# A change to a kernel

A Trainium2 kernel in Tile. Each change is traced through the code before it is run; then its result is given, and at the end why.

## The inputs

From the reference program:

~~~python
D_MODEL = 2048
BATCH = 1
SEQ = 256
DEPTH = 1
MEM_LEN = 256
ROPE_THETA = 500000.0
EPS = 1e-6
Q_BLOCK = 128
NEG = -1e30
NSA_HEADS = 16
NSA_KV_HEADS = 4
NSA_HPG = NSA_HEADS // NSA_KV_HEADS
NSA_DK = 96
NSA_DV = 64
NSA_ROT = NSA_DK // 4
CMP_BLOCK = 32
CMP_STRIDE = 16
SEL_BLOCK = 64
SEL_TOPK = 16
WINDOW = 512
MLA_HEADS = 16
MLA_NOPE = 64
MLA_ROPE = 32
MLA_DV = 64
MLA_Q_RANK = 512
MLA_KV_RANK = 256
XA_HEADS = 4
XA_DIM = 128
D_FF = 4 * D_MODEL
SPLITS = (NSA_HEADS * NSA_DK,
          NSA_KV_HEADS * NSA_DK, NSA_KV_HEADS * NSA_DV,
          NSA_KV_HEADS * NSA_DK, NSA_KV_HEADS * NSA_DV,
          NSA_KV_HEADS * NSA_DK, NSA_KV_HEADS * NSA_DV,
          NSA_HEADS * 3,
          MLA_Q_RANK, MLA_KV_RANK, MLA_ROPE,
          D_MODEL, D_MODEL)
D_IN = (NSA_HEADS * NSA_DK + 3 * NSA_KV_HEADS * (NSA_DK + NSA_DV) + NSA_HEADS * 3
        + MLA_Q_RANK + MLA_KV_RANK + MLA_ROPE + 2 * D_MODEL)
PLE_DIM = 256
HEAD_DIM = 128
ATTN_HEADS = 8
def setup_inputs(seed=0):
    out = dict(first_inputs(seed))
    for name, value in second_inputs(seed + 1).items():
        if name != "x":
            out[name + "_2"] = value
    return out
def setup_inputs(seed=0):
    import zlib
    import numpy as np
    out = dict(_drawn_inputs(seed))
    spreads = {}
    factors = {'g_mix': 7.244,
     'cmp_pos_k': 8.0,
     'cmp_pos_v': 8.0,
     'mla_g_q': 8.0,
     'mla_g_kv': 8.0,
     'g_xattn': 8.0,
     'g_mem': 8.0,
     'g_mlp': 2.667,
     'q_norm_2': 8.0,
     'k_norm_2': 8.0,
     'g_ret_2': 3.051,
     'g_ple_2': 22.522,
     'b_ple_gate_2': 200.0}
    for name, (base, spread) in spreads.items():
        noise = np.random.default_rng([zlib.crc32(name.encode()), seed]).standard_normal(out[name].shape)
        drawn = base * np.exp(spread * noise) if base else spread * noise
        out[name] = __import__('jax').numpy.asarray(drawn.astype(out[name].dtype))
    for name, factor in factors.items():
        out[name] = (out[name] * factor).astype(out[name].dtype)
    return out
~~~

## The kernel

This version passes the check below. Parts that the changes do not touch are left out, as marked.

~~~python
from contextlib import ExitStack
import numpy as np
import concourse.bass as bass
import concourse.tile as tile
from concourse import mybir
from concourse._compat import with_exitstack
F32 = mybir.dt.float32
F32R = mybir.dt.float32r
BF16 = mybir.dt.bfloat16
AF = mybir.ActivationFunctionType
ALU = mybir.AluOpType
AX = mybir.AxisListType
PSUM = bass.MemoryType.PSUM
T = 256
D = 2048
EPS = 1e-6
NEG = -1e30
NSA_ORDER = dict(q=0, kc=1536, vc=1920, ks=2176, vs=2560, kw=2816, vw=3200, g=3456)
C_MLA = 3504
# ... lines 20 to 23 left out
def _tables():
# ... lines 25 to 27 left out
    def rope(inv):
        ang = np.arange(T, dtype=f)[:, None] * inv.astype(f)[None, :]
        return [tok(np.cos(ang).astype(f)), tok(np.sin(ang).astype(f))]
# ... lines 31 to 58 left out
        self.w, self.row0, self.nkt, self.c, self.n = w, row0, nkt, c, n
        self.raw = None
class Plan:
    def __init__(self):
        self.ev = []
        self.pend = []
    def f(self, fn):
        self.ev.append(("f", fn))
# ... lines 67 to 75 left out
    def defer(self, n, fn):
        self.pend.append((n, fn))
    def flush(self):
        for _, g in self.pend:
            self.f(g)
        self.pend = []
    def merge(self, steps, filler, lead=0.0, frac=1.0):
        total = sum(e[0] == "p" for e in filler)
        done = at = 0
        n = len(steps)
        for i in range(n + 1):
            goal = total if i == n else min(total, (lead + i / n) * total * frac)
            while at < len(filler) and (done < goal or filler[at][0] == "f"):
                if filler[at][0] == "p":
                    done += 1
                self.ev.append(filler[at])
                at += 1
            if i < n:
                self.ev.append(("f", steps[i]))
        self.ev.extend(filler[at:])
def cut(c0, c1):
    n = c1 - c0
    full = n // 512
    rest = n - full * 512
    out = [(c0 + 512 * i, 512) for i in range(full)]
    if rest and rest < 256:
        full -= 1
        out = out[:full]
        a = (512 + rest) // 4 * 2
        out += [(c0 + 512 * full, a), (c0 + 512 * full + a, 512 + rest - a)]
    elif rest:
        out.append((c0 + 512 * full, rest))
    return out
@with_exitstack
def block_kernel(ctx: ExitStack, tc: tile.TileContext, ins, out):
    nc = tc.nc
    PE, ACT, DVE, POOL = nc.tensor, nc.scalar, nc.vector, nc.gpsimd
    R_BUFS, H_BUFS = 3, 4
    def w2(name):
        return ins[name][0]
    const = ctx.enter_context(tc.tile_pool(name="const", bufs=1))
# ... lines 117 to 120 left out
    rawp = ctx.enter_context(tc.tile_pool(name="rawp", bufs=R_BUFS))
    hlp = ctx.enter_context(tc.tile_pool(name="hlp", bufs=H_BUFS))
# ... lines 123 to 125 left out
    def slot(tag, shape, dt=F32):
        return big.tile(shape, dt, tag=tag, name=tag)
    def xpair(s):
        return (slot(f"x{s}h", [128, 16, 256], F32R), slot(f"x{s}l", [128, 16, 256], F32R))
    def t2(shape=(128, 512), dt=F32):
        return t2p.tile(list(shape), dt, tag="t2", name="t2")
    def t4(shape, dt=F32):
        return t4p.tile(list(shape), dt, tag="t4", name="t4")
    def sm(n):
        return smp.tile([128, 8], F32, tag="sm", name="sm")[:, :n]
    def mbank():
        return mp.tile([128, 512], F32, tag="m", name="m")
    tab = const.tile([128, TABLES.shape[1]], F32, name="tab")
    gcol = const.tile([128, N_GAIN], F32, name="gcol")
# ... lines 140 to 153 stand in the diff
        return tab[:, a:a + n]
    ident = tb("ident")
    def gain(name):
        i = GAINS.index(name)
        a = sum(GAIN_K[:i])
        return lambda kt: gcol[:, a + kt:a + kt + 1]
    def rsqrt(dst, ss, dim):
        ACT.activation(out=dst, in_=ss, func=AF.Sqrt, scale=1.0 / dim, bias=eps)
        DVE.reciprocal(out=dst, in_=dst)
    def split(hi, lo, src, g=None):
# ... lines 164 to 166 left out
        else:
            ACT.activation(out=hi, in_=src, func=AF.Copy, scale=g)
            DVE.scalar_tensor_tensor(
                out=lo, in0=src, scalar=g, in1=hi.bitcast(F32), op0=ALU.mult, op1=ALU.subtract)
    def fetch(ch):
        ch.raw = rawp.tile([128, 4, 512], F32, tag="raw", name="raw")
        nc.sync.dma_start(
# ... lines 174 to 184 stand in the diff
        chunks = []
        for e in pieces:
            if not chunks or chunks[-1] is not e[1]:
                chunks.append(e[1])
        assert len(set(map(id, chunks))) == len(chunks)
        st = dict(dma=0, conv=0, freed=0)
        ready = {}
        def dma_to(n):
            while st["dma"] < min(n, len(chunks)):
                fetch(chunks[st["dma"]])
                st["dma"] += 1
        def conv_to(n):
            while st["conv"] < min(n, len(pieces)):
                _, ch, k0, nk, _ = pieces[st["conv"]]
                ready[st["conv"]] = convert(ch, k0, nk)
                st["conv"] += 1
                if k0 + nk == ch.nkt:
                    st["freed"] += 1
                    dma_to(st["freed"] + R_BUFS)
        i = 0
        for e in events:
# ... lines 206 to 212 stand in the diff
                i += 1
    def linear(plan, w, kt_n, c0, c1, x, evac, row0=0, xk0=0, nb=None):
        blocks = nb or cut(c0, c1)
        for b, (c, n) in enumerate(blocks):
            acc = []
# ... lines 218 to 232 stand in the diff
                                PE.matmul(o, lhsT=xh[:, xk0 + kt, ts], rhs=lo[:, j, :n], start=False, stop=False)
                                PE.matmul(o, lhsT=xl[:, xk0 + kt, ts], rhs=hi[:, j, :n], start=False,
                                          stop=(kt == kt_n - 1))
                    plan.piece(ch, k0, nk, fn)
            plan.f(lambda b=b, c=c, n=n, acc=acc: evac(b, c - c0, n, [a[:, :n] for a in acc]))
    def to_T(src, x, kt0, nkt, g=None):
        for j0 in range(0, nkt, 2):
# ... lines 240 to 247 left out
            else:
                for j in range(m):
                    kt = kt0 + j0 + j
                    split(x[0][:, kt, :], x[1][:, kt, :], ps[:, j * 256:j * 256 + 256], g(kt))
    def square_sum(src, acc, junk):
        ACT.activation(out=junk, in_=src, func=AF.Square, accum_out=acc)
    def rope(eng, x1, x2, c1, s1, c2, s2, shape):
# ... lines 255 to 266 left out
        eng.tensor_tensor(out=x2, in0=x2, in1=b, op=ALU.add)
    def bc(ap, shape):
        return ap.to_broadcast(list(shape))
    def attend(units, scale):
        stt = {}
        def scores(u):
            U = units[u]
# ... lines 274 to 283 stand in the diff
            p = t2()
            for i in range(n):
                ACT.activation(out=p[:, i * nk:(i + 1) * nk], in_=ps[:, i * nk:(i + 1) * nk], func=AF.Exp,
                               scale=scale, bias=mx[:, i:i + 1], accum_out=sums[:, i:i + 1])
            stt[u] = (p, sums, nk, n)
        def turn(u):
            p, sums, nk, n = stt[u]
# ... lines 291 to 303 left out
        def values(u):
            U = units[u]
            pt, rs, nk, n = stt.pop(u)
# ... lines 307 to 309 left out
            for i in range(n):
                nb = nk // 128
# ... lines 312 to 315 left out
        steps = []
        for i in range(len(units) + 2):
# ... lines 318 to 323 left out
            if i < len(units):
                steps.append(("scores", i, lambda u=i: scores(u)))
        return steps
    main = Plan()
    S = {}
    x_d, mem_d = ins["x"], ins["mem"]
    rstd0, rq, rkv, rh1, rmem, rmlp = (keep(2) for _ in range(6))
# ... lines 331 to 367 stand in the diff
            self.key = key
        def __getitem__(self, i):
            return S[self.key][i]
    XA, XB = Pair("A"), Pair("B")
    def scaled_copy(dst, src, r):
        ACT.activation(out=dst, in_=src, func=AF.Copy, scale=r)
    def evac_m(b, c, n, ps):
        if b == 0:
            S["zm"] = [t4([128, 1024]) for _ in range(2)]
        for t in range(2):
            scaled_copy(S["zm"][t][:, c:c + n], ps[t], rstd0[:, t:t + 1])
    w_in = w2("w_in")
    linear(pl, w_in, 16, C_MLA, C_GA, XA, evac_m)
    cnt = 0
    for e in pl.ev:
# ... lines 383 to 405 stand in the diff
            rope(POOL, k[:, None, 0:16], k[:, None, 16:32], c[:, None, :], s[:, None, :], c[:, None, :],
                 s[:, None, :], (1, 16))
    def krope_T():
        ps = mbank()
        for t in range(2):
            PE.transpose(ps[0:32, t * 128:t * 128 + 128], S["zm"][t][:, 768:800], ident)
        S["krT"] = slot("bd", [128, 4, 4, 64])[0:32].rearrange("p a b c -> p (a b c)")[:, 0:256]
        DVE.tensor_copy(S["krT"], ps[0:32, 0:256])
    zn = {}
    def evac_z(b, c, n, ps):
        if b == 0:
            for t in range(2):
                zn[t] = slot(("xBh", "xBl")[t], [128, 3504])
# ... lines 419 to 432 stand in the diff
        for t in range(2):
            scaled_copy(S["qm"][:, t, c:c + n], ps[t], rq[:, t:t + 1])
        if b == 2:
            for t in range(2):
                q = S["qm"][:, t, :].rearrange("p (h d) -> p h d", d=96)
                cc = bc(tb("cos_b")[:, None, 16 * t:16 * t + 16], [128, 16, 16])
                sc = bc(tb("sin_b")[:, None, 16 * t:16 * t + 16], [128, 16, 16])
                rope(POOL, q[:, :, 64:80], q[:, :, 80:96], cc, sc, cc, sc, (16, 16))
    def evac_ukv(which):
        def fn(b, c, n, ps):
            if b == 0 and which == 0:
                S["kv"] = slot("Gb", [128, 2, 2, 1024])
            for t in range(2):
                scaled_copy(S["kv"][:, which, t, c:c + n], ps[t], rkv[:, t:t + 1])
# ... lines 447 to 451 left out
    sc96 = 96 ** -0.5
    qT, kT = {}, {}
    def heads_T(dst, src, width, heads):
        for i0 in range(0, heads, 2):
# ... lines 456 to 469 left out
        ps = mbank()
# ... lines 471 to 479 left out
    def tri_units(g, q_of, k_of, v_of, dv, evac_of):
        us = []
        for t, hs in ((0, (0, 1, 2, 3)), (1, (0, 1)), (1, (2, 3))):
            nk = 128 * (t + 1)
            us.append(dict(
                ent=lambda t=t, hs=hs, nk=nk: [
# ... lines 486 to 489 left out
    def mla_evac(g, t, hs):
        def fn(po, rs):
            if "ob" not in S:
                S["ob"] = slot("h1", [128, 2, 1024])
            n = len(hs)
            h = 4 * g + hs[0]
            o = S["ob"][:, t, h * 64:(h + n) * 64].rearrange("p (a b) -> p a b", a=n)
            DVE.tensor_tensor(out=o, in0=po, in1=bc(rs.unsqueeze(2), [128, n, 64]), op=ALU.mult)
        return fn
    units = []
    for g in range(4):
        us = tri_units(
            g, lambda g, i: qT[g][0:96, i, :], lambda g, i: kT[g][0:96, i, :],
# ... lines 503 to 526 stand in the diff
    cmp_sb = const.tile([128, 4, 16], F32, name="kccT")
    def cmp_load():
        a = slot("Gb", [128, 4096])
        S["w1k"] = a[0:96, 0:3072].rearrange("p (i j) -> p i j", j=96)
        S["w2k"] = a[0:96, 3072:3168]
        S["w2v"] = a[0:64, 3168:3232]
        ACT.dma_start(out=S["w1k"], in_=w2("cmp_w1_k").rearrange("(i d) j -> d i j", d=96))
# ... lines 534 to 537 left out
    def cmp_kT():
        S["kcT"] = t4([128, 4, 256])[0:96]
        heads_T(S["kcT"], lambda t, i: zn[t][:, N["kc"] + 96 * i:N["kc"] + 96 * i + 96], 96, 4)
    def cmp_vT():
        S["vcT"] = t4([128, 4, 256])[0:64]
        ps = mbank()
# ... lines 544 to 548 left out
        ACT.activation(out=vv[:, :, 0, :], in_=ps[0:64, :].rearrange("p (a b) -> p a b", a=2), func=AF.Copy)
        DVE.tensor_copy(vv[:, :, 1, :], ps[64:128, :].rearrange("p (a b) -> p a b", a=2))
    def cmp_mm(d, src, pos, wkey, quarter):
        if quarter == 0:
            S["cps"] = mbank()
        i0 = 8 * quarter
# ... lines 555 to 561 stand in the diff
    def gelu2(d, dst):
        x, y = t2([128, 512])[0:d, 0:60], t2([128, 512])[0:d, 0:60]
        DVE.tensor_copy(x, S["cps"][0:d, 0:60])
        DVE.tensor_tensor(out=y, in0=x, in1=x, op=ALU.mult)
        DVE.tensor_scalar(out=y, in0=y, scalar1=0.044715, scalar2=1.0, op0=ALU.mult, op1=ALU.add)
        DVE.tensor_tensor(out=y, in0=y, in1=x, op=ALU.mult)
        ACT.activation(out=y, in_=y, func=AF.Tanh, scale=float(np.sqrt(2.0 / np.pi)))
        DVE.scalar_tensor_tensor(out=dst, in0=y, scalar=1.0, in1=x, op0=ALU.add, op1=ALU.mult)
# ... lines 570 to 574 left out
        ps = mbank()
        PE.matmul(ps[0:96, 0:60], lhsT=S["w2k"], rhs=S["g2k"], start=True, stop=True)
        DVE.memset(cmp_sb, 0.0)
        DVE.tensor_scalar(out=cmp_sb[0:96, :, 0:15], in0=ps[0:96, 0:60].rearrange("p (a b) -> p a b", a=4),
                          scalar1=0.5, scalar2=None, op0=ALU.mult)
# ... lines 580 to 588 left out
        ps = mbank()
# ... lines 590 to 608 left out
        ps = mbank()
# ... lines 610 to 621 left out
        DVE.tensor_reduce(out=mx, in_=s8, axis=AX.X, op=ALU.max)
        POOL.tensor_tensor(out=s8, in0=s8, in1=bc(mx.unsqueeze(2), [128, 8, 16]), op=ALU.subtract)
# ... lines 624 to 627 left out
        DVE.tensor_reduce(out=sums, in_=pc[:, :, :, 0:16].rearrange("p t h c -> p (t h) c"), axis=AX.X, op=ALU.add)
        DVE.tensor_scalar(out=sums, in0=sums, scalar1=1e-30, scalar2=None, op0=ALU.max)
        DVE.reciprocal(out=sums, in_=sums)
        DVE.tensor_tensor(out=sums.rearrange("p (t h) -> p t h", t=2), in0=sums.rearrange("p (t h) -> p t h", t=2),
                          in1=gv[:, :, 4 * g:4 * g + 4, 0], op=ALU.mult)
        S["cs", g] = sums
    def cmp_turn(g):
        ps = mbank()
# ... lines 636 to 642 left out
        ps = mbank()
# ... lines 644 to 652 left out
    def nsa_evac(kind):
        def of(g, t, hs):
            def fn(po, rs):
                n = len(hs)
                h = 4 * g + hs[0]
                DVE.tensor_tensor(out=rs, in0=rs, in1=gv[:, t, h:h + n, 1 + kind], op=ALU.mult)
                o = S["oa"][:, t, h * 64:(h + n) * 64].rearrange("p (a b) -> p a b", a=n)
                tmp = t2()[:, :n * 64].rearrange("p (a b) -> p a b", a=n)
                DVE.tensor_tensor(out=tmp, in0=po, in1=bc(rs.unsqueeze(2), [128, n, 64]), op=ALU.mult)
                POOL.tensor_tensor(out=o, in0=o, in1=tmp, op=ALU.add)
            return fn
        return of
    gates = Plan()
    def evac_gate(which):
        tag = ("Ga", "Gb")[which]
        def fn(b, c, n, ps):
            if b == 0:
                S[tag] = slot(tag, [128, 2, 2048])
            for t in range(2):
                scaled_copy(S[tag][:, t, c:c + n], ps[t], rstd0[:, t:t + 1])
# ... lines 673 to 681 stand in the diff
    steps += [cmp_v2, cmp_v3]
    units = []
    for g in range(4):
        for kind, vo in ((0, N["vs"]), (1, N["vw"])):
            units += tri_units(
# ... lines 687 to 691 left out
    for kind, u, fn in attend(units, sc96):
        g = u // 6
        if u % 6 == 0 and kind == "scores":
            inserted.append(lambda g=g: cmp_scores(g))
        inserted.append(fn)
        if u % 6 == 0 and kind == "turn":
            inserted.append(lambda g=g: cmp_turn(g))
# ... lines 699 to 717 stand in the diff
    def evac_o(which, n):
        tag = ("Ga", "Gb")[which]
        def fn(b, c, w, ps):
            for t in range(2):
                a = t2()
                DVE.tensor_tensor(out=a, in0=ps[t], in1=S[tag][:, t, 512 * n:512 * n + 512], op=ALU.mult)
                if which == 1:
                    mix[n, t] = a
                else:
                    POOL.tensor_tensor(out=mix[n, t], in0=mix[n, t], in1=a, op=ALU.add)
        return fn
    def mixed_T(n):
        if n == 0:
            S["A2"] = xpair("A")
        to_T(lambda t, j: mix[n, t][:, 128 * j:128 * j + 128], S["A2"], 4 * n, 4)
    for n in range(4):
# ... lines 734 to 740 stand in the diff
        for t in range(2):
            h[t] = slot(f"h{t}", [128, 2048])
            nc.sync.dma_start(out=h[t], in_=x_d[128 * t:128 * t + 128, :])
    def acc_h(c, n, ps, scale=None):
        for t in range(2):
            o = h[t][:, c:c + n]
            if scale is None:
                DVE.tensor_tensor(out=o, in0=ps[t], in1=o, op=ALU.add)
            else:
                DVE.scalar_tensor_tensor(out=o, in0=ps[t], scalar=scale[:, t:t + 1], in1=o, op0=ALU.mult, op1=ALU.add)
    def h_stat(n, ss):
        for t in range(2):
            square_sum(h[t][:, 512 * n:512 * n + 512], ss[:, 4 * t + n:4 * t + n + 1], t2())
    def h_rstd(dst, ss):
        a = sm(2)
        DVE.tensor_reduce(out=a, in_=ss.rearrange("p (t n) -> p t n", t=2), axis=AX.X, op=ALU.add)
        rsqrt(dst, a, D)
    def h_T(n, key, sl, g):
# ... lines 759 to 781 stand in the diff
        S["mem"] = slot("Gb", [128, 2, 2048])
        nc.sync.dma_start(out=S["mem"], in_=mem_d.rearrange("(t p) d -> p t d", p=128))
    def mem_stat():
        ss = sm(8)
        for t in range(2):
# ... lines 787 to 793 left out
        for kt in range(2 * i, 2 * i + 2):
# ... lines 795 to 807 left out
    def evac_x(key, r):
        def fn(b, c, n, ps):
            if key == "qx":
                S["xg"] = slot("Gb", [128, 4, 2, 512])
            i = ("qx", "kx", "vx").index(key)
            S[key] = [S["xg"][:, i, t, :] for t in range(2)]
            for t in range(2):
                scaled_copy(S[key][t], ps[t], r[:, t:t + 1])
# ... lines 816 to 819 left out
    main.pend = []
# ... lines 821 to 828 left out
        S[dst] = t4([128, 4, 256])
# ... lines 830 to 832 left out
    ev = kv.ev
# ... lines 834 to 838 left out
    def x_evac(t, hs):
        def fn(po, rs):
            S["ox", t] = S["xg"][:, 3, t, :]
            n = len(hs)
            o = S["ox", t][:, hs[0] * 128:(hs[0] + n) * 128].rearrange("p (a b) -> p a b", a=n)
            DVE.tensor_tensor(out=o, in0=po, in1=bc(rs.unsqueeze(2), [128, n, 128]), op=ALU.mult)
        return fn
    units = []
    for t, hs in ((0, (0, 1)), (1, (0, 1)), (0, (2, 3)), (1, (2, 3))):
        units.append(dict(
            ent=lambda t=t, hs=hs: [(S["qxT"][:, i, t * 128:t * 128 + 128], S["kxT"][:, i, :], 256, False) for i in hs],
# ... lines 850 to 852 left out
    ev = kv.ev
# ... lines 854 to 856 left out
    main.merge([s[2] for s in xs if s[0] != "values"], ev[2:])
    for s in xs:
        if s[0] == "values":
            main.f(s[2])
    def x_oT():
        a = slot("Ga", [128, 2, 4, 256], F32R)
# ... lines 863 to 875 stand in the diff
        def fn(b, c, n, ps):
            for t in range(2):
                r, q = t2(), t2()
                ACT.activation(out=r, in_=ps[t], func=AF.Relu)
                DVE.scalar_tensor_tensor(out=q, in0=ps[t], scalar=0.0, in1=r, op0=ALU.max, op1=ALU.mult)
                hid[t] = q
                hid[j, t] = q
        return fn
    def hid_T(j, sl):
        if j % 4 == 0:
            S["HID"] = xpair(sl)
        src = [hid[j, 0], hid[j, 1]]
        to_T(lambda t, i: src[t][:, 128 * i:128 * i + 128], S["HID"], 4 * (j % 4), 4)
    gfb = {}
    def load_gf():
        gfb[0] = slot("Ga", [128, 2048])
        nc.sync.dma_start(out=gfb[0], in_=ins["g_final"].partition_broadcast(128))
    ssf = keep(8)
# ... lines 894 to 913 stand in the diff
            main.defer(2, lambda j=j: hid_T(j, "A"))
            if j == 12:
                main.f(load_gf)
# ... lines 917 to 927 stand in the diff
            POOL.tensor_scalar(out=h[t], in0=h[t], scalar1=r_a[:, t:t + 1], scalar2=None, op0=ALU.mult)
    def qk_tables():
        for i, nm in enumerate(("q_norm_2", "k_norm_2")):
            g = t2([128, 512])[:, 0:128]
            nc.sync.dma_start(out=g, in_=ins[nm].partition_broadcast(128))
# ... lines 933 to 941 left out
    def evac_z2(b, c, n, ps):
# ... lines 943 to 945 left out
        for t in range(2):
            scaled_copy(z2[t][:, c:c + n], ps[t], r_b[:, t:t + 1])
    def evac_zr(b, c, n, ps):
        if b == 0:
            zr[0] = slot("Ga", [128, 2, 2048])
            zr[1] = slot("Gb", [128, 2, 2048])
# ... lines 952 to 965 stand in the diff
    z2p = Plan()
    linear(z2p, w_in2, 16, 0, 3072, XH3, evac_z2)
    z2p.pend = main.pend
# ... lines 969 to 975 stand in the diff
            n_p += 1
# ... lines 977 to 989 stand in the diff
        k = t4([128, 4, 256])
        heads_T(k, lambda t, i: z2[t][:, 1024 + (4 * g + i) * 128:1024 + (4 * g + i) * 128 + 128], 128, 4)
        qT[g], kT[g] = q, k
    def moba_evac(g, t, hs):
        def fn(po, rs):
            n = len(hs)
            hh = 4 * g + hs[0]
            o = z2[t][:, hh * 128:(hh + n) * 128].rearrange("p (a b) -> p a b", a=n)
            DVE.tensor_tensor(out=o, in0=po, in1=bc(rs.unsqueeze(2), [128, n, 128]), op=ALU.mult)
        return fn
    units = []
# ... lines 1001 to 1023 left out
        ps = mbank()
# ... lines 1025 to 1029 left out
        DVE.scalar_tensor_tensor(out=a[:, 0:256], in0=ps[:, 0:256], scalar=sx, in1=dec[:, 0:256],
                                 op0=ALU.mult, op1=ALU.mult)
        DVE.scalar_tensor_tensor(out=a[:, 256:384], in0=ps[:, 256:384], scalar=sx, in1=dec[:, 0:128],
                                 op0=ALU.mult, op1=ALU.mult)
# ... lines 1034 to 1061 left out
    def b2_oT(which, half):
        if "O2" not in S:
            S["O2"] = xpair("B")
        src = (lambda t: z2[t]) if which == 0 else (lambda t: zr[0][:, t, :])
        g = None
        if which:
            gr = gain("g_ret_2")
            g = lambda kt: gr(kt - 8)
        to_T(lambda t, j: src(t)[:, 512 * half + 128 * j:512 * half + 128 * j + 128], S["O2"], 8 * which + 4 * half, 4, g)
# ... lines 1071 to 1078 left out
    ret_steps = [lambda: ret_prep(0), lambda: ret_scores(0)]
    for hh in range(8):
        if hh == 3:
            ret_steps.append(lambda: ret_prep(1))
        if hh < 7:
            ret_steps.append(lambda hh=hh: ret_scores(hh + 1))
# ... lines 1085 to 1099 stand in the diff
        def fn(b, c, n, ps):
            for t in range(2):
                sg[t] = sg[j, t] = t2()
                ACT.activation(out=sg[j, t], in_=ps[t], func=AF.Silu, scale=rffn[:, t:t + 1])
        return fn
    def evac_up(j):
        def fn(b, c, n, ps):
            for t in range(2):
                q = sg[j, t]
                DVE.scalar_tensor_tensor(out=q, in0=ps[t], scalar=rffn[:, t:t + 1], in1=q, op0=ALU.mult, op1=ALU.mult)
                hid[j, t] = q
# ... lines 1111 to 1121 left out
    for hb, nj in enumerate((4, 4, 3)):
        for j in range(4 * hb, 4 * hb + nj):
            linear(main, w2("w_gate_2"), 16, 0, 0, XH4, evac_gate2(j), nb=[(512 * j, 512)])
            linear(main, w2("w_up_2"), 16, 0, 0, XH4, evac_up(j), nb=[(512 * j, 512)])
            main.defer(2, lambda j=j: hid_T(j, "B"))
        if hb < 2:
            linear(main, w2("w_down_2"), 16, 0, 2048, XHID, lambda b, c, n, ps: acc_h(c, n, ps), row0=2048 * hb)
# ... lines 1129 to 1151 stand in the diff
    "w_in", "cmp_w1_k", "cmp_w2_k", "cmp_w1_v", "cmp_w2_v", "mla_w_uq", "mla_w_uk", "mla_w_uv", "w_o_nsa", "w_o_mla",
    "w_out", "xa_wq", "xa_wkv", "xa_wo", "w_ff1", "w_ff2", "w_in_2", "w_o_2", "w_gate_2", "w_up_2", "w_down_2",
    "w_ple_gate_2", "w_ple_proj_2",
]
def host_layout(inputs):
# ... lines 1157 to 1182 left out
~~~

## The check

Each version is built for the chip and then run in the instruction-level simulator with its race detector on. The run must end, and the outputs must be finite and agree with the reference within bounds. A version can fail by a data race, a semaphore race, a deadlock, NaN or inf, wrong values, a read of memory that it has not written, or a refusal by the build. The simulator fills memory that was never written with NaN and refuses most reads of bytes that still belong to an earlier tile. Tile gives a tile its slot at its first write; tiles of one tag take their slots in the order in which the code first writes them, while other ready work may be reordered; a deadlock over slots is found when the kernel is built.

## Change 1, to the kernel above

~~~diff
--- before.py
+++ after.py
@@ -140,14 +140,14 @@
     posk = const.tile([96, 32], F32, name="posk")
     posv = const.tile([64, 32], F32, name="posv")
     identb = const.tile([128, 128], BF16, name="identb")
-    maskb = const.tile([128, 128], BF16, name="maskb")
+    maskb = const.tile([128, 2, 512], BF16, name="maskb")
     eps = const.tile([128, 1], F32, name="eps")
-    stat = const.tile([128, 160], F32, name="stat")
+    stat = const.tile([128, 192], F32, name="stat")
     stat_at = [0]
     def keep(n):
         a = stat_at[0]
         stat_at[0] += n
-        assert stat_at[0] <= 160
+        assert stat_at[0] <= 192
         return stat[:, a:a + n]
     def tb(name):
         a, n = TAB_AT[name]
@@ -174,11 +174,11 @@
             out=ch.raw[:, :ch.nkt, :ch.n],
             in_=ch.w[ch.row0:ch.row0 + 128 * ch.nkt, ch.c:ch.c + ch.n].rearrange("(k p) n -> p k n", p=128))
     def convert(ch, k0, nk):
-        hi = hlp.tile([128, 2, 512], F32R, tag="hi", name="hi")
-        lo = hlp.tile([128, 2, 512], F32R, tag="lo", name="lo")
+        hi, lo = (hlp.tile([128, 1024], F32R, tag=a, name=a)[:, :nk * ch.n].rearrange("p (k n) -> p k n", n=ch.n)
+                  for a in ("hi", "lo"))
         src = ch.raw[:, k0:k0 + nk, :ch.n]
-        ACT.activation(out=hi[:, :nk, :ch.n], in_=src, func=AF.Copy)
-        DVE.tensor_tensor(out=lo[:, :nk, :ch.n], in0=src, in1=hi[:, :nk, :ch.n].bitcast(F32), op=ALU.subtract)
+        ACT.activation(out=hi, in_=src, func=AF.Copy)
+        DVE.tensor_tensor(out=lo, in0=src, in1=hi.bitcast(F32), op=ALU.subtract)
         return hi, lo
     def run(events):
         pieces = [e for e in events if e[0] == "p"]
@@ -206,7 +206,7 @@
             if e[0] == "f":
                 e[1]()
             elif e[0] == "start":
-                dma_to(R_BUFS)
+                dma_to(e[1])
             else:
                 conv_to(i + 3)
                 e[4](*ready.pop(i))
@@ -218,15 +218,16 @@
             for k in range(0, kt_n, 4):
                 m = min(4, kt_n - k)
                 ch = Chunk(w, row0 + 128 * k, m, c, n)
-                for k0 in range(0, m, 2):
-                    nk = min(2, m - k0)
+                step = 4 if n <= 256 else 2
+                for k0 in range(0, m, step):
+                    nk = min(step, m - k0)
                     def fn(hi, lo, k=k, k0=k0, nk=nk, n=n, acc=acc):
                         if not acc:
                             acc.extend(accp.tile([128, 512], F32, tag="acc", name="acc") for _ in range(2))
                         xh, xl = x[0], x[1]
-                        for j in range(nk):
-                            kt = k + k0 + j
-                            for t in range(2):
+                        for t in range(2):
+                            for j in range(nk):
+                                kt = k + k0 + j
                                 o = acc[t][:, :n]
                                 ts = slice(t * 128, t * 128 + 128)
                                 PE.matmul(o, lhsT=xh[:, xk0 + kt, ts], rhs=hi[:, j, :n], start=(kt == 0), stop=False)
@@ -274,10 +275,11 @@
             ent = U["ent"]()
             nk, n = ent[0][2], len(ent)
             ps = mbank()
-            for i, (lhsT, rhs, _, causal) in enumerate(ent):
-                PE.matmul(ps[:, i * nk:(i + 1) * nk], lhsT=lhsT, rhs=rhs, start=True, stop=not causal)
-                if causal:
-                    PE.matmul(ps[:, (i + 1) * nk - 128:(i + 1) * nk], lhsT=identb, rhs=maskb, start=False, stop=True)
+            causal = ent[0][3]
+            if causal:
+                PE.matmul(ps, lhsT=identb, rhs=maskb[:, nk // 128 - 1, :], start=True, stop=False)
+            for i, (lhsT, rhs, _, _) in enumerate(ent):
+                PE.matmul(ps[:, i * nk:(i + 1) * nk], lhsT=lhsT, rhs=rhs, start=not causal, stop=True)
             mx, sums = sm(n), sm(n)
             DVE.tensor_reduce(out=mx, in_=ps[:, :n * nk].rearrange("p (a b) -> p a b", a=n), axis=AX.X, op=ALU.max)
             DVE.tensor_scalar(out=mx, in0=mx, scalar1=-scale, scalar2=None, op0=ALU.mult)
@@ -331,37 +333,51 @@
     r2mlp = keep(2)
     ss8 = keep(8)
     gsig = keep(96)
+    def load_xt(k0, nk):
+        nc.sync.dma_start(
+            out=S["xT"][:, k0:k0 + nk, :],
+            in_=ins["x_t"][128 * k0:128 * (k0 + nk), :].rearrange("(k p) t -> p k t", p=128))
     def start():
         ACT.dma_start(out=gcol, in_=ins["gain_cols"])
         S["xT"] = slot("Ga", [128, 16, 256])
-        for i in range(4):
-            ACT.dma_start(
-                out=S["xT"][:, 4 * i:4 * i + 4, :],
-                in_=ins["x_t"][512 * i:512 * i + 512, :].rearrange("(k p) t -> p k t", p=128))
+        S["A"] = xpair("A")
+        S["x0"] = slot("Gb", [128, 2, 2048])
+        DVE.memset(eps, EPS)
+        load_xt(0, 2)
+    def start2():
+        load_xt(2, 2)
+    def start3():
+        load_xt(4, 4)
+        load_xt(8, 8)
+    def start4():
+        nc.sync.dma_start(out=S["x0"], in_=x_d.rearrange("(t p) d -> p t d", p=128))
         ACT.dma_start(out=tab, in_=ins["tables"])
         ACT.dma_start(out=posk, in_=ins["pos_k_t"])
         ACT.dma_start(out=posv, in_=ins["pos_v_t"])
-        DVE.memset(eps, EPS)
-        S["x0"] = slot("Gb", [128, 2, 2048])
-    def start2():
-        nc.sync.dma_start(out=S["x0"], in_=x_d.rearrange("(t p) d -> p t d", p=128))
-        S["A"] = xpair("A")
     def x_split(i):
         g = gain("g_mix")
-        for kt in range(4 * i, 4 * i + 4):
+        for kt in range(2 * i, 2 * i + 2):
             split(S["A"][0][:, kt, :], S["A"][1][:, kt, :], S["xT"][:, kt, :], g(kt))
     def x_stat():
         DVE.tensor_copy(identb, ident)
-        DVE.tensor_copy(maskb, tb("mask"))
+        DVE.memset(maskb, 0.0)
+        for i in range(4):
+            DVE.tensor_copy(maskb[:, 0, 128 * i:128 * i + 128], tb("mask"))
+        for i in (1, 3):
+            DVE.tensor_copy(maskb[:, 1, 128 * i:128 * i + 128], tb("mask"))
         ss = sm(2)
         junk = slot("h0", [128, 2048])
         for t in range(2):
             square_sum(S["x0"][:, t, :], ss[:, t:t + 1], junk)
         rsqrt(rstd0, ss, D)
     main.f(start)
-    main.ev.append(("start",))
+    main.ev.append(("start", 1))
     main.f(start2)
     main.f(lambda: x_split(0))
+    main.ev.append(("start", 2))
+    main.f(start3)
+    main.ev.append(("start", 3))
+    main.f(start4)
     pl = Plan()
     class Pair:
         def __init__(self, key):
@@ -383,23 +399,28 @@
         main.ev.append(e)
         if e[0] == "p":
             cnt += 1
-            if cnt in (1, 2, 3):
+            if cnt < 8:
                 main.f(lambda i=cnt: x_split(i))
-            if cnt == 5:
+            if cnt == 9:
                 main.f(x_stat)
-    def mla_stat():
-        ssq, ssk = sm(2), sm(2)
-        for t in range(2):
-            square_sum(S["zm"][t][:, 0:512], ssq[:, t:t + 1], t2())
-            square_sum(S["zm"][t][:, 512:768], ssk[:, t:t + 1], t2()[:, :256])
-        rsqrt(rq, ssq, 512)
-        rsqrt(rkv, ssk, 256)
-        cq = slot("h0", [128, 2, 4, 256], F32R)
-        ck = slot("h1", [128, 2, 2, 256], F32R)
-        S["cq"] = (cq[:, 0], cq[:, 1])
-        S["ckv"] = (ck[:, 0], ck[:, 1])
-        to_T(lambda t, j: S["zm"][t][:, 128 * j:128 * j + 128], S["cq"], 0, 4, gain("mla_g_q"))
-        to_T(lambda t, j: S["zm"][t][:, 512 + 128 * j:640 + 128 * j], S["ckv"], 0, 2, gain("mla_g_kv"))
+    def mla_T(which, j):
+        zm = S["zm"]
+        if which == 0:
+            if j == 0:
+                a = slot("h0", [128, 2, 4, 256], F32R)
+                S["cq"] = (a[:, 0], a[:, 1])
+            to_T(lambda t, i: zm[t][:, 128 * (j + i):128 * (j + i) + 128], S["cq"], j, 2, gain("mla_g_q"))
+        else:
+            a = slot("h1", [128, 2, 2, 256], F32R)
+            S["ckv"] = (a[:, 0], a[:, 1])
+            to_T(lambda t, i: zm[t][:, 512 + 128 * i:640 + 128 * i], S["ckv"], 0, 2, gain("mla_g_kv"))
+    def mla_stat(which):
+        w = (512, 256)[which]
+        ss = sm(2)
+        for t in range(2):
+            square_sum(S["zm"][t][:, 512 * which:512 * which + w], ss[:, t:t + 1], t2()[:, :w])
+        rsqrt((rq, rkv)[which], ss, w)
+    def krope():
         for t in range(2):
             k = S["zm"][t][:, 768:800]
             c, s = tb("cos_b")[:, 16 * t:16 * t + 16], tb("sin_b")[:, 16 * t:16 * t + 16]
@@ -419,14 +440,15 @@
         for t in range(2):
             scaled_copy(zn[t][:, c:c + n], ps[t], rstd0[:, t:t + 1])
     zp = Plan()
-    linear(zp, w_in, 16, 0, C_MLA, XA, evac_z)
+    linear(zp, w_in, 16, 0, C_MLA, XA, evac_z, nb=cut(1536, C_MLA) + cut(0, 1536))
     first = [i for i, e in enumerate(zp.ev) if e[0] == "f"][0] + 1
     z_first, z_rest = zp.ev[:first], zp.ev[first:]
-    main.ev.append(z_first[0])
-    main.f(mla_stat)
-    main.ev.append(z_first[1])
-    main.f(krope_T)
-    main.ev.extend(z_first[2:])
+    main.f(krope)
+    for i, fn in enumerate((lambda: mla_T(0, 0), lambda: mla_T(0, 2), lambda: mla_T(1, 0), lambda: mla_stat(0),
+                            lambda: mla_stat(1), krope_T)):
+        main.ev.append(z_first[i])
+        main.f(fn)
+    main.ev.extend(z_first[6:])
     def evac_uq(b, c, n, ps):
         if b == 0:
             S["qm"] = slot("Ga", [128, 2, 1536])
@@ -503,24 +525,27 @@
             lambda g, i, k: S["kv"][:, 1, k, (4 * g + i) * 64:(4 * g + i) * 64 + 64], 64, mla_evac)
         us[0]["prep"] = lambda g=g: mla_prep(g)
         units += us
-    main.merge([s[2] for s in attend(units, sc96)], z_rest)
     N = NSA_ORDER
-    def nsa_rope():
+    def nsa_rope_k():
         for t in range(2):
             c = tb("cos_a")[:, 12 * t:12 * t + 12]
             s = tb("sin_a")[:, 12 * t:12 * t + 12]
             k = zn[t][:, N["kc"]:N["kc"] + 1920].rearrange("p (a c) -> p a c", c=640)[:, :, 0:384]
             k = k.rearrange("p a (g d) -> p a g d", d=96)
             sh = [128, 3, 4, 12]
-            rope(POOL, k[:, :, :, 0:12], k[:, :, :, 12:24], bc(c[:, None, None, :], sh), bc(s[:, None, None, :], sh),
-                 bc(c[:, None, None, :], sh), bc(s[:, None, None, :], sh), (3, 4, 12))
-        for t in range(2):
-            c = tb("cos_a")[:, 12 * t:12 * t + 12]
-            s = tb("sin_a")[:, 12 * t:12 * t + 12]
+            c, s = bc(c[:, None, None, :], sh), bc(s[:, None, None, :], sh)
+            rope(POOL, k[:, :, :, 0:12], k[:, :, :, 12:24], c, s, c, s, (3, 4, 12))
+    evs = [i for i, e in enumerate(z_rest) if e[0] == "f"]
+    z_rest.insert(evs[2] + 1, ("f", nsa_rope_k))
+    main.merge([s[2] for s in attend(units, sc96)], z_rest)
+    def nsa_rope_q():
+        for t in range(2):
             q = zn[t][:, 0:1536].rearrange("p (h d) -> p h d", d=96)
             sh = [128, 16, 12]
-            rope(POOL, q[:, :, 0:12], q[:, :, 12:24], bc(c[:, None, :], sh), bc(s[:, None, :], sh),
-                 bc(c[:, None, :], sh), bc(s[:, None, :], sh), (16, 12))
+            c = bc(tb("cos_a")[:, None, 12 * t:12 * t + 12], sh)
+            s = bc(tb("sin_a")[:, None, 12 * t:12 * t + 12], sh)
+            rope(POOL, q[:, :, 0:12], q[:, :, 12:24], c, s, c, s, (16, 12))
+    def nsa_gate():
         for t in range(2):
             ACT.activation(out=gsig[:, 48 * t:48 * t + 48], in_=zn[t][:, N["g"]:N["g"] + 48], func=AF.Sigmoid)
     gv = gsig.rearrange("p (t h s) -> p t h s", t=2, s=3)
@@ -555,7 +580,7 @@
         kp = t2([128, 8, 4, 15])[0:d]
         c0, s0 = i0 // 16, i0 % 16
         win = S[src].rearrange("p g (c s) -> p s g c", s=16)[:, s0:s0 + 8, :, c0:c0 + 15]
-        POOL.tensor_tensor(out=kp, in0=win, in1=bc(pos[:, i0:i0 + 8].unsqueeze(2).unsqueeze(3), [d, 8, 4, 15]), op=ALU.add)
+        DVE.tensor_tensor(out=kp, in0=win, in1=bc(pos[:, i0:i0 + 8].unsqueeze(2).unsqueeze(3), [d, 8, 4, 15]), op=ALU.add)
         for i in range(8):
             PE.matmul(S["cps"][0:d, 0:60], lhsT=S[wkey][:, i0 + i, :],
                       rhs=kp[:, i].rearrange("p a b -> p (a b)"), start=(i0 + i == 0), stop=(i0 + i == 31))
@@ -673,9 +698,9 @@
         return fn
     linear(gates, w_in, 16, C_GA, C_GB, XA, evac_gate(0))
     linear(gates, w_in, 16, C_GB, 8400, XA, evac_gate(1))
-    tail = len(gates.ev) - 3
+    tail = len(gates.ev) - 5
     g_body, g_tail = gates.ev[:tail], gates.ev[tail:]
-    steps = [nsa_rope, cmp_load, cmp_kT, cmp_vT]
+    steps = [cmp_load, nsa_rope_q, cmp_kT, nsa_gate, cmp_vT]
     steps += [lambda i=i: cmp_mm(96, "kcT", posk, "w1k", i) for i in range(4)]
     steps += [cmp_k2, cmp_k3]
     steps += [lambda i=i: cmp_mm(64, "vcT", posv, "w1v", i) for i in range(4)]
@@ -699,19 +724,23 @@
         if u % 6 == 1 and kind == "scores":
             inserted.append(lambda g=g: cmp_values(g))
     main.merge(steps + inserted, g_body)
-    def oT(which, key):
+    def oT(which, key, j0):
         if "O" not in S:
             S["O"] = xpair("B")
         src = S[key]
-        to_T(lambda t, j: src[:, t, 128 * j:128 * j + 128], S["O"], 8 * which, 8)
-    main.f(lambda: oT(1, "ob"))
-    main.ev.extend(g_tail)
-    def gate_sig(n):
-        for tag in ("Ga", "Gb"):
-            for t in range(2):
-                a = S[tag][:, t, 512 * n:512 * n + 512]
-                ACT.activation(out=a, in_=a, func=AF.Sigmoid)
-    main.f(lambda: (oT(0, "oa"), gate_sig(0)))
+        to_T(lambda t, j: src[:, t, 128 * (j0 + j):128 * (j0 + j) + 128], S["O"], 8 * which + j0, 4)
+    def gate_sig(which, n):
+        tag = ("Ga", "Gb")[which]
+        for t in range(2):
+            a = S[tag][:, t, 512 * n:512 * n + 512]
+            ACT.activation(out=a, in_=a, func=AF.Sigmoid)
+    for e, fn in zip(g_tail, (lambda: oT(1, "ob", 0), lambda: oT(1, "ob", 4), lambda: oT(0, "oa", 0),
+                              lambda: oT(0, "oa", 4), None)):
+        main.ev.append(e)
+        if fn:
+            main.f(fn)
+    main.defer(1, lambda: gate_sig(1, 0))
+    main.defer(2, lambda: gate_sig(0, 0))
     XO = Pair("O")
     mix = {}
     S_m = {}
@@ -734,7 +763,8 @@
         linear(main, w2("w_o_mla"), 8, 0, 0, XO, evac_o(1, n), xk0=8, nb=[(512 * n, 512)])
         linear(main, w2("w_o_nsa"), 8, 0, 0, XO, evac_o(0, n), xk0=0, nb=[(512 * n, 512)])
         if n < 3:
-            main.f(lambda n=n: gate_sig(n + 1))
+            main.defer(1, lambda n=n: gate_sig(1, n + 1))
+            main.defer(3, lambda n=n: gate_sig(0, n + 1))
         main.defer(2, lambda n=n: mixed_T(n))
     h = {}
     def load_h():
@@ -759,23 +789,20 @@
         if n == 0:
             S[key] = xpair(sl)
         to_T(lambda t, j: h[t][:, 512 * n + 128 * j:512 * n + 128 * j + 128], S[key], 4 * n, 4, g)
-    def after_h(plan, key, sl, gname, dst, lag=2):
-        def make(scale=None):
-            def evac(b, c, n, ps):
-                acc_h(c, n, ps, scale)
-                h_stat(b, ss8)
-                if b == 3:
-                    h_rstd(dst, ss8)
-            return evac
-        return make
-    def linear_h(plan, w, kt_n, x, evac, turn, **kw):
+    def linear_h(plan, w, kt_n, x, acc, turn, stat, fin, lag=(2, 2, 2, 2), slag=(3, 3, 3, 4), **kw):
         for n in range(4):
-            linear(plan, w, kt_n, 0, 0, x, lambda b, c, m, ps, n=n: evac(n, 512 * n, m, ps), nb=[(512 * n, 512)], **kw)
-            plan.defer(2, lambda n=n: turn(n))
+            linear(plan, w, kt_n, 0, 0, x, lambda b, c, m, ps, n=n: acc(n, 512 * n, m, ps), nb=[(512 * n, 512)], **kw)
+            plan.defer(lag[n], lambda n=n: turn(n))
+            plan.defer(slag[n], lambda n=n: stat(n))
+        plan.defer(max(lag[3], slag[3]) + 1, fin)
+    def plain(n, c, m, ps):
+        acc_h(c, m, ps)
+    def stat8(n):
+        h_stat(n, ss8)
     main.f(load_h)
     X2 = Pair("A2")
-    ev1 = after_h(main, "H1", "B", "g_xattn", rh1)()
-    linear_h(main, w2("w_out"), 16, X2, ev1, lambda n: h_T(n, "H1", "B", gain("g_xattn")))
+    linear_h(main, w2("w_out"), 16, X2, plain, lambda n: h_T(n, "H1", "B", gain("g_xattn")), stat8,
+             lambda: h_rstd(rh1, ss8))
     def mem_load():
         S["memT"] = slot("Ga", [128, 16, 256])
         nc.sync.dma_start(out=S["memT"], in_=ins["mem_t"].rearrange("(k p) t -> p k t", p=128))
@@ -863,13 +890,12 @@
         S["XO"] = (a[:, 0], a[:, 1])
         to_T(lambda t, j: S["ox", t][:, 128 * j:128 * j + 128], S["XO"], 0, 4)
     main.f(x_oT)
-    ev2 = after_h(main, "H2", "B", "g_mlp", rmlp)()
     XXO = Pair("XO")
-    def ev2b(n, c, m, ps):
-        ev2(n, c, m, ps)
-        if n == 3:
-            DVE.tensor_tensor(out=r2mlp, in0=rmlp, in1=rmlp, op=ALU.mult)
-    linear_h(main, w2("xa_wo"), 4, XXO, ev2b, lambda n: h_T(n, "H2", "B", gain("g_mlp")))
+    def fin2():
+        h_rstd(rmlp, ss8)
+        DVE.tensor_tensor(out=r2mlp, in0=rmlp, in1=rmlp, op=ALU.mult)
+    linear_h(main, w2("xa_wo"), 4, XXO, plain, lambda n: h_T(n, "H2", "B", gain("g_mlp")), stat8, fin2,
+             lag=(2, 3, 4, 5), slag=(7, 8, 9, 10))
     XH2, XHID = Pair("H2"), Pair("HID")
     hid = {}
     def evac_ff1(j):
@@ -894,20 +920,23 @@
     r_a, r_b = keep(2), keep(2)
     def evac_last(n, c, m, ps):
         acc_h(c, m, ps, r2mlp)
+    def turn_last(n):
+        h_T(n, "H3", "B", gain("g_mix_2"))
+        h_stat(n, ssf)
+    def stat_last(n):
         h_stat(n, ss8)
         for t in range(2):
-            a = h[t][:, c:c + m]
-            POOL.tensor_tensor(out=a, in0=a, in1=gfb[0][:, c:c + m], op=ALU.mult)
-        h_stat(n, ssf)
-        if n == 3:
-            a, b = sm(2), sm(2)
-            DVE.tensor_reduce(out=a, in_=ss8.rearrange("p (t n) -> p t n", t=2), axis=AX.X, op=ALU.add)
-            DVE.tensor_reduce(out=b, in_=ssf.rearrange("p (t n) -> p t n", t=2), axis=AX.X, op=ALU.add)
-            rsqrt(r_a, a, D)
-            DVE.tensor_tensor(out=b, in0=b, in1=r_a, op=ALU.mult)
-            DVE.tensor_tensor(out=b, in0=b, in1=r_a, op=ALU.mult)
-            rsqrt(r_b, b, D)
-            DVE.tensor_tensor(out=r_b, in0=r_b, in1=r_a, op=ALU.mult)
+            a = h[t][:, 512 * n:512 * n + 512]
+            POOL.tensor_tensor(out=a, in0=a, in1=gfb[0][:, 512 * n:512 * n + 512], op=ALU.mult)
+    def fin_last():
+        a, b = sm(2), sm(2)
+        DVE.tensor_reduce(out=a, in_=ss8.rearrange("p (t n) -> p t n", t=2), axis=AX.X, op=ALU.add)
+        DVE.tensor_reduce(out=b, in_=ssf.rearrange("p (t n) -> p t n", t=2), axis=AX.X, op=ALU.add)
+        rsqrt(r_a, a, D)
+        DVE.tensor_tensor(out=b, in0=b, in1=r_a, op=ALU.mult)
+        DVE.tensor_tensor(out=b, in0=b, in1=r_a, op=ALU.mult)
+        rsqrt(r_b, b, D)
+        DVE.tensor_tensor(out=r_b, in0=r_b, in1=r_a, op=ALU.mult)
     for hb in range(4):
         for j in range(4 * hb, 4 * hb + 4):
             linear(main, w2("w_ff1"), 16, 0, 0, XH2, evac_ff1(j), nb=[(512 * j, 512)])
@@ -917,11 +946,11 @@
         if hb < 3:
             linear(main, w2("w_ff2"), 16, 0, 2048, XHID, lambda b, c, n, ps: acc_h(c, n, ps, r2mlp), row0=2048 * hb)
         else:
-            linear_h(main, w2("w_ff2"), 16, XHID, evac_last, lambda n: h_T(n, "H3", "B", gain("g_mix_2")),
-                     row0=2048 * hb)
+            linear_h(main, w2("w_ff2"), 16, XHID, evac_last, turn_last, stat_last, fin_last,
+                     lag=(3, 3, 3, 3), slag=(1, 1, 1, 1), row0=2048 * hb)
     XH3 = Pair("H3")
     z2, zr = {}, {}
-    ssq = keep(8)
+    ssqk = keep(32)
     qkt = {}
     def x1_final():
         for t in range(2):
@@ -952,14 +981,19 @@
         for t in range(2):
             scaled_copy(zr[c // 2048][:, t, c % 2048:c % 2048 + n], ps[t], r_b[:, t:t + 1])
     qk = {}
+    def qk_sq(i, t, a):
+        z = z2[t][:, 1024 * i + 512 * a:1024 * i + 512 * a + 512]
+        S["sq", i, t, a] = t2()
+        POOL.tensor_tensor(out=S["sq", i, t, a], in0=z, in1=z, op=ALU.mult)
+    def qk_sum(i, t, a):
+        sq = S["sq", i, t, a].rearrange("p (h d) -> p h d", d=128)
+        o = 8 * (2 * i + t) + 4 * a
+        DVE.tensor_reduce(out=ssqk[:, o:o + 4], in_=sq, axis=AX.X, op=ALU.add)
+    def qk_rsqrt(i):
+        rsqrt(ssqk[:, 16 * i:16 * i + 16], ssqk[:, 16 * i:16 * i + 16], 128)
     def qk_norm(i, t):
         z = z2[t][:, 1024 * i:1024 * i + 1024].rearrange("p (h d) -> p h d", d=128)
-        ss = sm(8)
-        for a in range(2):
-            sq = t2([128, 4, 128])
-            POOL.tensor_tensor(out=sq, in0=z[:, 4 * a:4 * a + 4], in1=z[:, 4 * a:4 * a + 4], op=ALU.mult)
-            DVE.tensor_reduce(out=ss[:, 4 * a:4 * a + 4], in_=sq, axis=AX.X, op=ALU.add)
-        rsqrt(ss, ss, 128)
+        ss = ssqk[:, 8 * (2 * i + t):8 * (2 * i + t) + 8]
         DVE.tensor_tensor(out=z, in0=z, in1=bc(ss.unsqueeze(2), [128, 8, 128]), op=ALU.mult)
         c1, s1, c2, s2 = (bc(qkt[i][:, t, k_][:, None, :], [128, 8, 64]) for k_ in range(4))
         rope(POOL, z[:, :, 0:64], z[:, :, 64:128], c1, s1, c2, s2, (8, 64))
@@ -969,7 +1003,21 @@
     main.pend = []
     pend = z2p.pend
     n_p = 0
-    qn = [(0, 0), (0, 1), (1, 0), (1, 1)]
+    at_piece = {}
+    def when(p, fn, *a):
+        at_piece.setdefault(p, []).append(lambda: fn(*a))
+    when(7, qk_tables)
+    when(11, x1_final)
+    for i in range(2):
+        p = 9 + 16 * i
+        for a in range(2):
+            when(p + 8 * a, qk_sq, i, 0, a)
+            when(p + 8 * a + 1, qk_sq, i, 1, a)
+            when(p + 8 * a + 3, qk_sum, i, 0, a)
+            when(p + 8 * a + 4, qk_sum, i, 1, a)
+        when(p + 13, qk_rsqrt, i)
+        when(p + 14, qk_norm, i, 0)
+        when(p + 19, qk_norm, i, 1)
     for e in z2p.ev:
         main.ev.append(e)
         if e[0] == "p":
@@ -977,13 +1025,8 @@
             for n, g in pend:
                 if n == n_p:
                     main.f(g)
-            if n_p == 8:
-                main.f(qk_tables)
-            if n_p == 10:
-                main.f(x1_final)
-            if n_p in (18, 20, 35, 38):
-                a = qn.pop(0)
-                main.f(lambda a=a: qk_norm(*a))
+            for fn in at_piece.get(n_p, ()):
+                main.f(fn)
     def moba_prep(g):
         q = t4([128, 4, 256])
         heads_T(q, lambda t, i: z2[t][:, (4 * g + i) * 128:(4 * g + i) * 128 + 128], 128, 4)
@@ -1085,15 +1128,15 @@
         ret_steps.append(lambda hh=hh: ret_values(hh))
     main.merge(ret_steps, late)
     main.f(lambda: b2_oT(0, 0))
-    main.f(lambda: b2_oT(0, 1))
+    main.defer(1, lambda: b2_oT(0, 1))
     main.f(silu_rg)
     main.f(ret_gate)
     rffn, rple = keep(2), keep(2)
     XO2 = Pair("O2")
-    ev3 = after_h(main, "H4", "A", "g_ffn_2", rffn)()
-    main.defer(1, lambda: b2_oT(1, 0))
-    main.defer(2, lambda: b2_oT(1, 1))
-    linear_h(main, w2("w_o_2"), 16, XO2, ev3, lambda n: h_T(n, "H4", "A", gain("g_ffn_2")))
+    main.defer(3, lambda: b2_oT(1, 0))
+    main.defer(5, lambda: b2_oT(1, 1))
+    linear_h(main, w2("w_o_2"), 16, XO2, plain, lambda n: h_T(n, "H4", "A", gain("g_ffn_2")), stat8,
+             lambda: h_rstd(rffn, ss8))
     XH4 = Pair("H4")
     sg = {}
     def evac_gate2(j):
@@ -1129,23 +1172,30 @@
         else:
             main.f(load_b)
             main.defer(16, split_p)
-            ev4 = after_h(main, "H5", "A", "g_ple_2", rple)()
-            linear_h(main, w2("w_down_2"), 12, XHID, ev4, lambda n: h_T(n, "H5", "A", gain("g_ple_2")), row0=2048 * hb)
+            linear_h(main, w2("w_down_2"), 12, XHID, plain, lambda n: h_T(n, "H5", "A", gain("g_ple_2")), stat8,
+                     lambda: h_rstd(rple, ss8), row0=2048 * hb)
     def evac_pp(b, c, n, ps):
         for t in range(2):
             ACT.activation(out=S["pp"][:, t, c:c + n], in_=ps[t], func=AF.Copy)
     linear(main, w2("w_ple_proj_2"), 2, 0, 2048, Pair("pT"), evac_pp)
-    def evac_out(b, c, n, ps):
-        for t in range(2):
-            u = t2()[:, :n]
-            DVE.scalar_tensor_tensor(out=u, in0=ps[t], scalar=rple[:, t:t + 1], in1=S["bb"][:, c:c + n],
-                                     op0=ALU.mult, op1=ALU.add)
+    res = {}
+    def evac_out(n):
+        def fn(b, c, w, ps):
+            for t in range(2):
+                u = res[n, t] = t2()[:, :w]
+                DVE.scalar_tensor_tensor(out=u, in0=ps[t], scalar=rple[:, t:t + 1], in1=S["bb"][:, n:n + w],
+                                         op0=ALU.mult, op1=ALU.add)
+        return fn
+    def finish(n, w):
+        for t in range(2):
+            u = res[n, t]
             ACT.activation(out=u, in_=u, func=AF.Sigmoid)
-            DVE.tensor_tensor(out=u, in0=u, in1=S["pp"][:, t, c:c + n], op=ALU.mult)
-            DVE.tensor_tensor(out=u, in0=u, in1=h[t][:, c:c + n], op=ALU.add)
-            nc.sync.dma_start(out=out[128 * t:128 * t + 128, c:c + n], in_=u)
-    linear(main, w2("w_ple_gate_2"), 16, 0, 2048, Pair("H5"), evac_out,
-           nb=[(0, 512), (512, 512), (1024, 512), (1536, 256), (1792, 256)])
+            DVE.tensor_tensor(out=u, in0=u, in1=S["pp"][:, t, n:n + w], op=ALU.mult)
+            DVE.tensor_tensor(out=u, in0=u, in1=h[t][:, n:n + w], op=ALU.add)
+            nc.sync.dma_start(out=out[128 * t:128 * t + 128, n:n + w], in_=u)
+    for n, w in ((0, 512), (512, 512), (1024, 512), (1536, 256), (1792, 256)):
+        linear(main, w2("w_ple_gate_2"), 16, 0, 0, Pair("H5"), evac_out(n), nb=[(n, w)])
+        main.defer(1, lambda n=n, w=w: finish(n, w))
     main.flush()
     run(main.ev)
 _WEIGHTS = [
~~~

### Trace

1. The diff, in order.
   - `maskb` grows to [128,2,512] BF16; `stat` goes from 160 to 192 columns.
   - `convert` uses flat 1024-column `hi`/`lo` tiles viewed as (k n).
   - `dma_to(e[1])` follows numbered "start" events.
   - `linear` takes `step` 4 for n<=256 and puts t outside j.
   - `attend` writes the mask first over a whole bank.
   - Start-up: `load_xt`, `start`..`start4`, `x_split` of two kt, and `x_stat` moved from `cnt == 5` to `cnt == 9`.
   - `mla_stat` splits into `mla_T`, `mla_stat`, `krope`; the z columns are reordered; the rope is split; `cmp_mm` adds on DVE.
   - `oT` and `gate_sig` are spread; `linear_h` defers its statistics; qk norm uses `ssqk`; `finish` is deferred.

2. Const space. `maskb` goes from 256 to 2048 bytes per partition and `stat` grows by 128, so growth is 1920 bytes. The pool total cannot be formed from the printed lines. For `keep`, `ssq = keep(8)` becomes `ssqk = keep(32)`, a growth of 24; with at most 160 before, at most 184 <= 192 results.

3. `convert`. n=512 gives nk=2, so 1024 columns; n=256 with step 4 gives 4*256 = 1024; n=288 gives 2*288 = 576. All fit. The matmul reads `hi[:, j, :n]` in the same view. `k0 + nk == ch.nkt` still marks each chunk's end. Reordering t outside j leaves each accumulator's kt order, with `start=(kt == 0)` on its own bank.

4. "start" events. `dma_to(1)`, `dma_to(2)`, `dma_to(3)` all precede the first piece, so three raw slots are filled as before. No event with a bare `("start",)` remains in printed code.

5. `attend`. Does the mask cover exactly the scores? Triangular units are 4 heads x 128 and 2 heads x 256, both 512 columns. Half 0 holds four mask copies. Half 1 has zeros with copies at i=1 and 3, the last 128 columns of each head. On the chip the mask matmul with `start=True` sets the bits over all 512 columns, and each score matmul then adds, which is what the Trainium skill's PSUM page says for a matmul without `first_mm`. Unmasked columns add 0. The x units have causal False and keep `start=True`. The values match the old ones.

6. `x_split`. `x_split(0)` handles kt 0,1 before any piece. After piece p (1..7), `x_split(p)` handles kt 2p and 2p+1. Piece 2 reads kt 2,3 after `x_split(1)`; piece 8 reads kt 14,15 after `x_split(7)`. xT is loaded by three `load_xt` calls covering 0–1, 2–3, then 4–7 and 8–15. Every operand is written before its read.

7. `x_stat` at `cnt == 9`. Who reads `rstd0` first? `evac_m` does: `scaled_copy(S["zm"][t][:, c:c + n], ps[t], rstd0[:, t:t + 1])`. When is it emitted? `linear(pl, w_in, 16, C_MLA, C_GA, XA, evac_m)` begins at 3504. The gates run from C_GA to 8400 in two spans of 2048 (the slots `[128, 2, 2048]`), so C_GA = 8400 - 4096 = 4304 and the width is 800. `cut` gives full=1, rest=288, which is not below 256, so the blocks are 512 and 288.

8. Pieces per block. For n=512, `step` is 2; k runs 0,4,8,12, two pieces each, so 8 pieces. Then `plan.f(lambda b=b, ...: evac(...))` sits inside the loop over b, and `Plan.f` appends at once. So `pl.ev` is p1..p8, evac b=0, p9..p16, evac b=1.

9. The loop copies these in order: `main.ev.append(e)`, and only on a "p" does it count. At p8, cnt=8 and nothing is added. Next comes evac b=0. Next p9 is appended, cnt=9, and `main.f(x_stat)` follows. `run` walks events in this order and calls `e[1]()` for each "f". Thus the two ACT copies of evac b=0 that read `rstd0` are traced before `rsqrt(rstd0, ss, D)`. In the old code `cnt == 5` put `x_stat` after p5, ahead of that evac.

10. Could something else have written those bytes? `rstd0` is `keep(2)` of `stat`. Every other printed write into `stat` columns comes later, and none names `rstd0` outside `x_stat`. `eps` is a separate tile. Could Tile reorder the write ahead? Dependencies come from traced order, so the later write is a write-after-read against the copy; it cannot move before it. Could the lookahead `conv_to(i + 3)` help? It emits only conversions and weight fetches. The body of `Plan.piece` and some set-up lines are left out; no printed line shows a clearing of `stat`. The ScalarE scale operand therefore reads never-written memory. As `stat` gets its slot at its first write, the build may even meet a read of a tile with none.

11. The rest, briefly. `z_first` has 9 events (8 pieces and evac), so indices 0..5 are pieces and `krope_T` follows p6. `evs[2]` is the fourth block's evac, ending the k and v columns 1536–3504, and `nsa_rope_k` follows it. `g_tail` is 4 pieces plus the evac, matching five zip entries. `gate_sig(1, n)` at piece 1 and `gate_sig(0, n)` by piece 3 precede the evacs at pieces 4 and 8.

12. In z2, `qk_sq(0,0,0)` after p9 follows the evac at p8; i=1 begins at p25, after the evac at p24; the last norm is at p44 of 48. `fin_last` lands within four pieces, before the evac at p8 that reads `r_b`. `finish` remains under `main.flush()`. None of these fails.

13. Weighing: one fault is certain on every schedule and very early, namely `evac_m` for block 0 reading `rstd0` before `x_stat` writes it. The forecast is a read of never-written memory; NaN in `zm` would be its consequence if the read itself were not reported.

Verdict before the run: it reads memory that it has not written, or goes out of bounds (chance of passing: 4 in 100).

### Result

The version read memory that it had not written, or went out of bounds.

~~~text
RuntimeError: Attempt to read data for sbuf tensor stat_91 (id: 13) accessed memory that's uninitialized
~~~

## Why change 1 failed

Another version passed the same check. Against the failing version:

~~~diff
--- before.py
+++ after.py
@@ -279,7 +279,8 @@
             if causal:
                 PE.matmul(ps, lhsT=identb, rhs=maskb[:, nk // 128 - 1, :], start=True, stop=False)
             for i, (lhsT, rhs, _, _) in enumerate(ent):
-                PE.matmul(ps[:, i * nk:(i + 1) * nk], lhsT=lhsT, rhs=rhs, start=not causal, stop=True)
+                PE.matmul(ps[:, i * nk:(i + 1) * nk], lhsT=lhsT, rhs=rhs, start=not causal,
+                          stop=not causal or i == n - 1)
             mx, sums = sm(n), sm(n)
             DVE.tensor_reduce(out=mx, in_=ps[:, :n * nk].rearrange("p (a b) -> p a b", a=n), axis=AX.X, op=ALU.max)
             DVE.tensor_scalar(out=mx, in0=mx, scalar1=-scale, scalar2=None, op0=ALU.mult)
@@ -401,7 +402,7 @@
             cnt += 1
             if cnt < 8:
                 main.f(lambda i=cnt: x_split(i))
-            if cnt == 9:
+            if cnt == 6:
                 main.f(x_stat)
     def mla_T(which, j):
         zm = S["zm"]
~~~

The message names the tile `stat`. The read is the first traced one of its columns, in `evac_m`: `scaled_copy(S["zm"][t][:, c:c + n], ps[t], rstd0[:, t:t + 1])`.

C_GA - C_MLA = 4304 - 3504 = 800, so `cut` gives blocks of 512 and 288. A 512 block has kt_n = 16 and step 2, hence 8 pieces, and `plan.f` puts its evac right after piece 8. The loop appends `x_stat` only when `cnt == 9`, after that evac. So `rstd0`, written by `rsqrt(rstd0, ss, D)` in `x_stat`, is read before any write.

The rule is the code's order plus the checker's: a ScalarE scale operand in unwritten memory may as a rule not be read. Tile's traced order keeps the later write after the read, so no schedule saves it.

`if cnt == 6:` traces `x_stat` before the first evac and cures it. The other hunk changes only `stop` flags in `attend` and writes no column of `stat`, so it has no part in this message. The old kernel's `cnt == 5` did the same.

A chip could be harmed too: nothing in the code supplies those bytes. Block 0 is exactly the 512 query-latent columns, later normalised by `rq`, so a moderate positive stale scale would nearly cancel; zero, negative or NaN would not. Not run on a chip.

The trace in hindsight. The forecast was right, and by the real cause. Steps 7 to 10 decided it: 800 columns, blocks 512 and 288, eight pieces, evac, then `x_stat` after piece 9.

Step 6 is false in "three `load_xt` calls": there are four, namely (0,2), (2,2), (4,4) and (8,8). The coverage it lists is right. Step 11 is loose in "the k and v columns 1536–3504": those end at 3456 (`g=3456`), and the last 48 columns of that block are the gate columns.

Step 10 left open that "the build may even meet a read of a tile with none". The message is an uninitialized read of an allocated `stat_91`, so that doubt is settled. Its remark on `Plan.piece` rested on left-out lines, as did the deferred timings of steps 11 and 12, since only part of `Plan` is printed. No second fault was named.

To carry over. When a statistic's computation is moved to a later piece count, count the pieces of the first block (here 16 kt at 2 per piece, so 8) and, where the evac that follows the last of them reads the statistic, confirm that the statistic is traced before that evac.
